# A change to a kernel

A Trainium2 kernel in raw Bass. Each change is traced through the code before it is run; then its result is given, and at the end why.

## The inputs

From the reference program:

~~~python
D_MODEL = 1024
BATCH = 1
SEQ = 512
DEPTH = 2
D_MIX = D_MODEL
W_CONV = D_MIX // 4
W_GLA = D_MIX // 4
W_MLA = D_MIX // 4
W_CFM = D_MIX // 4
SC_WIDTH = 3
GLA_HEADS = 4
GLA_DV = W_GLA // GLA_HEADS
GLA_DK = GLA_DV // 2
GLA_LOWRANK = 16
GLA_TAU = 16.0
GLA_CHUNK = 64
MLA_HEADS = 4
MLA_V_DIM = W_MLA // MLA_HEADS
MLA_NOPE = 64
MLA_ROPE = 32
MLA_Q_RANK = 256
MLA_KV_RANK = 128
ROPE_BASE = 10000.0
Q_BLOCK = 128
CFM_WIDTH = 31
D_FF = 2816
FFN_CONV_WIDTH = 3
DN_ALPHA = (2.0 * DEPTH) ** 0.25
DN_BETA = (8.0 * DEPTH) ** -0.25
EPS = 1e-5
SPLIT_SIZES = (
    W_CONV, W_CONV, W_CONV,
    GLA_HEADS * GLA_DK, GLA_HEADS * GLA_DK, W_GLA, W_GLA,
    GLA_LOWRANK, GLA_LOWRANK,
    MLA_Q_RANK, MLA_KV_RANK, MLA_ROPE,
    2 * W_CFM,
)
D_IN = sum(SPLIT_SIZES)
DEPTH_2 = 1
CTX_LEN = 256
GRID_W = 64
MIX_W = 2 * D_MODEL
SSD_HEADDIM = 64
SSD_W = 3 * MIX_W // 4
SSD_HEADS = SSD_W // SSD_HEADDIM
SSD_GROUPS = 4
SSD_HPG = SSD_HEADS // SSD_GROUPS
SSD_STATE = 128
def setup_inputs(seed=0):
    out = dict(first_inputs(seed))
    for name, value in second_inputs(seed + 1).items():
        if name != "x":
            out[name + "_2"] = value
    return out
def setup_inputs(seed=0):
    import zlib
    import numpy as np
    out = dict(_drawn_inputs(seed))
    spreads = {}
    factors = {'b_gla_a': 8.0,
     'g_gla_head': 6.704,
     'g_mla_q': 6.305,
     'g_mla_kv': 4.272,
     'g_cfm_ln': 5.17,
     'b_cfm_ln': 4.92,
     'g_branch': 3.417,
     'ctx_2': 7.158,
     'c_ctx_2': 8.0,
     'b_mod_2': 2.88,
     'norm1_w_2': 5.312,
     'norm2_w_2': 3.384,
     'conv_b_2': 21.996,
     'd_skip_2': 35.232,
     'ssd_norm_w_2': 6.205,
     'pool_scale_2': 2.799,
     'router_b_2': 6.975,
     'b1_2': 24.877,
     'b2_2': 64.0,
     'final_norm_w_2': 8.148}
    for name, (base, spread) in spreads.items():
        noise = np.random.default_rng([zlib.crc32(name.encode()), seed]).standard_normal(out[name].shape)
        drawn = base * np.exp(spread * noise) if base else spread * noise
        out[name] = jnp.asarray(drawn.astype(out[name].dtype))
    for name, factor in factors.items():
        out[name] = (out[name] * factor).astype(out[name].dtype)
    return out
~~~

## The kernel

This version passes the check below. Parts that the changes do not touch are left out, as marked.

~~~python
from contextlib import ExitStack
import numpy as np
import concourse.bass as bass
from concourse import mybir
P = 128
T = 512
TB = T // P
D = 1024
KD = D // P
DEPTH = 2
D_FF = 2816
KF = D_FF // P
# ... lines 13 to 15 left out
NOPE = 64
ROPE = 32
MIX = 256
# ... lines 19 to 23 left out
GRID_W = 64
GRID_ROWS = T // GRID_W
POOL_WINDOWS = (2, 4, 8, 16)
POOL_PAD = max(POOL_WINDOWS) // 2
# ... lines 28 to 32 left out
SSD_HEADS = GROUPS * HPG
HEAD_W = 64
SSD_W = SSD_HEADS * HEAD_W
GW = HPG * HEAD_W
XC = SSD_W // P
# ... lines 38 to 41 left out
SPLITS = 6
# ... lines 43 to 54 left out
RING = 8
TILE = 1024
TWO_PI = 2.0 * np.pi
WORK = 26016
# ... lines 59 to 74 left out
def offsets(spec, start=0):
    out, at = {}, start
# ... lines 77 to 93 left out
class Count:
    def __init__(self, key, found, prefix=()):
        self.key, self.found, self.prefix, self.n = key, found, prefix, 0
    def note(self, *name):
        self.found[self.prefix + name] = (self.key, self.n)
    def up(self, *names):
        self.n += 1
        for name in names:
            self.note(*name)
        return 1
# ... lines 104 to 107 left out
def build(nc, io, marks, found):
    with ExitStack() as ctx:
        def sb(name, shape, dt=F32):
# ... lines 111 to 113 left out
        pe_done, act_done, dve_done = sem("pe_done"), sem("act_done"), sem("dve_done")
# ... lines 115 to 118 left out
        s_bias = sem("expert_biases_loaded")
# ... lines 120 to 134 left out
        s_res = sem("residual_moved")
        s_used = sem("weight_tile_used")
        s_tile = [sem(f"weight_slot{r}_loaded") for r in range(RING)]
        bank_pairs = [ctx.enter_context(nc.psum_tensor(f"bank{i}", [P, 1024], F32)) for i in range(4)]
        banks = [bank_pairs[i // 2][:, i % 2 * 512:(i % 2 + 1) * 512] for i in range(8)]
# ... lines 140 to 144 left out
        ring = sb("ring", [P, RING, TILE])
        hT = sb("hT", [P, KD, T])
        x_at = -(-nc.sbuf_base // 32) * 32
        xT = sb("xT", [P, KD, T])
        sq = sb("sq", [P, KD, T])
        rows_sb = sb("rows", [P, NROWS])
        csil = sb("csil", [P, 16])
        modv = sb("modv", [P, 48, 2])
        gains = sb("gains", [P, 3, KD])
# ... lines 154 to 160 stand in the diff
        def const(name):
            a, n = CONST_AT[name]
            return consts[:, a:a + n]
        def col(l, name, i=0):
            a = COMMON_AT[name][0] if l is None else at_ + l * LAYER_N + LAYER_AT[name][0]
            return cols[:, a + i:a + i + 1]
        def col2(name, i=0, n=1):
            a = BLOCK2_AT[name][0] + i
            return cols[:, a:a + n]
# ... lines 170 to 173 left out
        def region(n):
            place[0] += n
            assert place[0] <= WORK, place
            return work[:, place[0] - n:place[0]]
# ... lines 178 to 217 left out
        split_parts += [nc.alloc_sbuf_tensor_at(f"split_part{2 + i}", [P, TILE], F32R,
                                                offset=x_at + 4 * (KD * T + i * TILE))[:] for i in range(4)]
# ... lines 220 to 225 left out
        y_start = place[0]
# ... lines 227 to 232 left out
        xw, xs = region(SSD_W), region(SSD_W)
# ... lines 234 to 242 left out
        b_t = sq[:, 0:GROUPS, :]
        c_t = sq[:, GROUPS:2 * GROUPS, :]
        hc = work[:, seg_at:seg_at + KD * CTX].rearrange("p (k t) -> p k t", t=CTX)
        conv_x = xw[:, 0:2 * T].rearrange("p (r t) -> p r t", t=T)
        conv_c = xs[:, 0:2 * CTX].rearrange("p (r t) -> p r t", t=CTX)
        pad_x = padc[:].rearrange("p a t -> p (a t)")[:, 0:2 * (T + 4)].rearrange("p (r t) -> p r t", t=T + 4)
# ... lines 249 to 255 stand in the diff
        pooled = work[:, xw_at + 2 * T:xw_at + 6 * T].rearrange("p (r t) -> p r t", t=T)
        pool_raw = [a[:].rearrange("p a t -> p (a t)")[:, i * T:(i + 1) * T] for a in (padc, pads) for i in range(2)]
        def squares(width):
            if width == T:
                return sq[:]
            return hT[:, 0:KD * width // T, :].rearrange("p k t -> p (k t)").rearrange("p (k t) -> p k t", t=width)
# ... lines 262 to 270 left out
        w_parts = [nc.alloc_sbuf_tensor_at(f"w_part{i}", [P, TILE], F32R, offset=x_at + 4 * i * TILE)[:] for i in range(8)]
        w_parts += [parts(f"w_part{8 + i}", 1, TILE)[:, 0, :] for i in range(2 * SPLITS - 8)]
        w_hi, w_lo = w_parts[0::2], w_parts[1::2]
        biases = parts("biases", 1, 3 * D)[:, 0, :]
# ... lines 275 to 282 left out
        biases_raw = work[:, raw_at:raw_at + 3 * D]
# ... lines 284 to 308 left out
        def when(*name):
            return marks[name][1] if marks is not None else 1
        def reached(*name):
            return (sems[marks[name][0]], marks[name][1]) if marks is not None else (pe_done, 1)
# ... lines 313 to 321 left out
        def bank_of(*name):
            return banks[marks[("bank",) + name][1] if marks is not None else 0]
        @block.sync
        def _(sp):
# ... lines 326 to 330 left out
            sp.dma_start(pos_i[64:128, :], io["positions"].to_broadcast([64, T])).then_inc(s_pos, 16)
            sp.dma_start(rows_sb[:], io["rows"].to_broadcast([P, NROWS])).then_inc(s_pos, 16)
            n_tiles = io["wstream"].shape[0]
            for n in range(n_tiles):
                if n >= RING:
                    sp.wait_ge(s_used, n + 1 - RING)
                sp.dma_start(ring[:, n % RING, :], io["wstream"][tile_at(n)]).then_inc(s_tile[n % RING], 16)
# ... lines 338 to 342 left out
            def load(e, t, signal, count):
# ... lines 344 to 349 left out
                sp.dma_start(ring[:, t % RING, :], src).then_inc(s_tile[t % RING], 16)
# ... lines 351 to 363 left out
            last = blocks_but_last(sp)
# ... lines 365 to 367 left out
            sp.wait_ge(s_put, last * 16 + 16)
# ... lines 369 to 371 left out
            sp.dma_start(io["out"].rearrange("p (k t) -> p k t", t=T), xT[:]).then_inc(s_out, 16)
            sp.wait_ge(s_out, 16)
        @block.gpsimd
        def _(pool):
# ... lines 376 to 379 left out
            did = Count("pool", found)
# ... lines 381 to 383 left out
            pool.wait_ge(pe_done, when("full", "up", DEPTH - 1, KF - 1, 1))
            pool.dma_start(hc, io["ctx"].rearrange("p (k t) -> p k t", t=CTX)).then_inc(s_ctx, 16)
            pool.wait_ge(act_done, when("norm_out", ("ln2", DEPTH - 1), KD - 1))
            pool.dma_start(residual.rearrange("p (k t) -> p k t", t=T), hT[:]).then_inc(s_res, 16)
# ... lines 388 to 394 stand in the diff
                    pool.dma_start(biases_raw[half * 32:half * 32 + 32, at:at + n], io[name]).then_inc(s_bias, 16)
            nc.gpsimd.iota(slot_row, pattern=[[P, TB]], base=T, channel_multiplier=1,
                           allow_small_or_imprecise_dtypes=True).then_inc(pool_done, did.up())
            nc.gpsimd.iota(token_row, pattern=[[P, TB]], base=-T, channel_multiplier=1,
# ... lines 399 to 404 left out
            pool.wait_ge(pe_done, when("full", "out2", KD - 1))
# ... lines 406 to 439 left out
            pool.wait_ge(dve_done, when("biases"))
# ... lines 441 to 471 left out
            last = blocks_but_last(pool)
# ... lines 473 to 476 left out
        def _(pe):
            did = Count("pe", found)
            state = {"job": 0, "tile": 0, "pending": 0, "stream": 0, "mod": 0}
            holder = [None] * 8
            def bank(*name):
                b = state["job"] % 8
                state["job"] += 1
                if holder[b] is not None:
                    pe.wait_ge(*reached("free", *holder[b]))
                holder[b] = name
                found[("bank",) + name] = ("bank", b)
                return banks[b]
            def mm(out, l, r, start, stop, *full):
                ins = nc.tensor.matmul(out, l, r, start=start, stop=stop)
                if full:
                    ins.then_inc(pe_done, did.up(("full",) + full))
                elif state["pending"]:
                    ins.then_inc(s_used, state["pending"])
                    state["pending"] = 0
            def loaded(index):
                n = state["tile"]
                state["tile"] += 1
                found[("tile", n)] = ("tile", index)
                pe.wait_ge(s_tile[n % RING], 16 * (n // RING + 1))
                return ring[:, n % RING, :]
            def tile():
                if state["stream"] == MOD_AT:
                    state["stream"] += 6 * KD
                state["stream"] += 1
                return loaded(state["stream"] - 1)
            def modulation(c):
                out = bank("mod_rows", c)
                pe.wait_ge(act_done, when("csil"))
                first = state["tile"] % RING
# ... lines 511 to 523 left out
            def modulation_turned(c):
                pe.wait_ge(act_done, when("mod_rows_kept", c))
                out = bank("mod", c)
                for i in range(4):
                    ins = nc.tensor.transpose(out[:, i * P:(i + 1) * P], mod_rows[:, c % 2, i * P:(i + 1) * P], ident)
                ins.then_inc(pe_done, did.up(("full", "mod", c)))
            def used(n=1):
                state["pending"] += n
# ... lines 532 to 557 left out
            def running(kind, tag, src, k, ready):
                if k == 0:
                    state[kind] = bank(kind, tag)
                pe.wait_ge(*reached(*ready, k))
                mm(state[kind][:], ones_d, src[:, k, :], k == 0, k == KD - 1, *((kind, tag) if k == KD - 1 else ()))
# ... lines 563 to 579 left out
            ident, ones, ones_mix, ones_d = const("ident"), const("ones"), const("ones_mix"), const("ones_d")
            norm(("in",), xT, 0, KD, ones_d)
            for l in range(DEPTH):
# ... lines 583 to 697 left out
                first = state["stream"]
# ... lines 699 to 709 left out
                def first_pair():
                    (hi0, lo0), (hi1, lo1) = split_tile(0), split_tile(1)
                    outs = [bank("up", l, 0, v) for v in range(2)]
# ... lines 713 to 729 left out
                def up(t, c, v):
                    hi, lo = split_tile(t)
                    pe.wait_ge(dve_done, when("w_lo", l, t))
                    out = bank("up", l, c, v)
                    for k in range(KD):
                        three(out, hi, lo, h_hi, h_lo, k, k, k == 0, k == KD - 1,
                              *(("up", l, c, v) if k == KD - 1 else ()))
                    did.note("split_used", l, t)
                    used()
                def down(t, p, m):
                    hi, lo = split_tile(t)
                    pe.wait_ge(dve_done, when("w_lo", l, t))
                    out = bank("down", l, p, m)
                    for c in range(8 * p, min(8 * p + 8, KF)):
                        if m == 0:
                            pe.wait_ge(dve_done, when("act_ff", l, c))
                        last = c in (8 * p + 7, KF - 1)
# ... lines 747 to 773 left out
            def turn(c):
                for kind, n, src in (("x", TB, conv_x[:, c % 2] if c < XC else b_t[:, c - XC]),
# ... lines 776 to 778 left out
                    for b in range(n):
                        ins = nc.tensor.transpose(out[:, b * P:(b + 1) * P], src[:, b * P:(b + 1) * P], ident)
                    ins.then_inc(pe_done, did.up(("full", "tok", kind, c)))
# ... lines 782 to 802 left out
            def pool_projection(g):
                w = loaded(after_conv + z_tiles + g).rearrange("p (k m) -> p k m", m=P)
                chunks(("pool", g), lambda k: w[:, k, :], lambda k: xT[:, k, :], KD)
                used()
            def gate_projection(cg, b):
                out = bank("z", cg, b)
                for k in range(KD):
                    if b == 0 and k % 2 == 0:
                        state["z", k // 2] = loaded(after_conv + 4 * cg + k // 2).rearrange("p (k n) -> p k n", n=512)
                    mm(out[:], xT[:, k, b * P:(b + 1) * P], state["z", k // 2][:, k % 2, :], k == 0, k == KD - 1,
                       *(("z", cg, b) if k == KD - 1 else ()))
                if b == TB - 1:
                    used(4)
            pool_projection(0)
            pe.wait_ge(dve_done, when("la"))
            out = bank("cs")
            for b in range(NB):
                for d, tri in enumerate((const("upto"), const("from"))):
                    a = b * DT_W + d * SSD_HEADS
                    mm(out[:, a:a + SSD_HEADS], tri, la[:, b, d * SSD_HEADS:(d + 1) * SSD_HEADS], True, True,
# ... lines 823 to 829 stand in the diff
            for s, (d, kind, b) in enumerate(SCAN):
                if kind == "c" and s in POOL_BEFORE:
                    pool_projection(POOL_BEFORE[s])
                if kind == "x":
                    c_of = lambda g: c_t[:, g, b * P:(b + 1) * P]
                    out = bank("cb", s)
                    for g in range(GROUPS):
                        mm(out[:, g * P:(g + 1) * P], b_t[:, g, b * P:(b + 1) * P], c_of(g), True, True,
# ... lines 838 to 840 left out
                    gate_projection(*divmod(s - 2 * CB, TB))
                    def segments(g):
                        pe.wait_ge(dve_done, when("seg_in", s, g))
                        for half in range(2):
                            mm(bank("seg", s, g, half)[:, 0:GW], const(("after", "before")[d]),
# ... lines 846 to 854 left out
                    for g in range(GROUPS):
                        if g == 0:
                            pe.wait_ge(dve_done, when("state", SCAN_PREV[s]))
                        mm(bank("yoff", s, g)[:, 0:GW], c_of(g), states[:, d, g * GW:(g + 1) * GW], True, True,
# ... lines 859 to 864 left out
                pe.wait_ge(dve_done, when("xw", s))
                for g in range(GROUPS):
                    src = (btok if kind == "x" else bctx)[:, b, g * P:(g + 1) * P]
                    mm(bank("st", s, g)[:, 0:GW], src, xw[:, g * GW:(g + 1) * GW], True, True, "st", s, g)
# ... lines 869 to 903 stand in the diff
            for b in range(TB):
                mm(out[:, b * EXPERTS:(b + 1) * EXPERTS], logits_t[:, b * P:(b + 1) * P], idents, True, True,
                   *(("logits",) if b == TB - 1 else ()))
            for b in range(TB):
                for half in range(2):
                    out = bank("h2t", b, half)
                    for k in range(4):
                        ins = nc.tensor.transpose(out[:, k * P:(k + 1) * P],
                                                  xT[:, half * 4 + k, b * P:(b + 1) * P], ident)
                    ins.then_inc(pe_done, did.up(("full", "h2t", b, half)))
            pe.wait_ge(dve_done, when("chosen"))
            out = bank("rank")
            for b in range(TB + 1):
                for c in range(min(b + 1, TB)):
                    mm(out[:, b * EXPERTS:(b + 1) * EXPERTS], const("before") if c == b else ones, chosen[:, c, :],
                       c == 0, c == min(b, TB - 1), *(("rank",) if (b, c) == (TB, TB - 1) else ()))
            assert state["stream"] == io["wstream"].shape[0] - PAD_TILES
            for b in range(8):
                if holder[b] is not None:
                    pe.wait_ge(*reached("free", *holder[b]))
                    holder[b] = None
            assert state["pending"] == 0
            def meta_of_slots():
                for b in range(TB):
                    ins = nc.tensor.matmul(banks[7][:, 0:4], pick[:, b, :], picks_e[:, b, :], start=b == 0,
                                           stop=b == TB - 1)
                return ins
            def x_turned(half):
                out = banks[(6, 0)[half]]
                for k in range(4):
                    ins = nc.tensor.transpose(out[:, k * P:(k + 1) * P],
                                              block_rows[:, (half * 4 + k) * P:(half * 4 + k + 1) * P], ident)
                return ins
            def first_x_of_slots(half):
                out = banks[(6, 0)[half]]
                for k in range(4):
                    c = half * 4 + k
                    for b in range(TB):
                        ins = nc.tensor.matmul(out[:, k * P:(k + 1) * P], h2[:, b, c * P:(c + 1) * P],
                                               pick_first[:, b, :].bitcast(F32), start=b == 0, stop=b == TB - 1)
                ins.then_inc(pe_done, did.up(("first_x_t", half)))
# ... lines 945 to 948 left out
            for i in range(2):
                ins = nc.tensor.matmul(banks[5][0:1, i * P:(i + 1) * P], tab[:, i:i + 1], ident, start=True, stop=True)
            ins.then_inc(pe_done, did.up(("table_turned",)))
            first_x_of_slots(1)
            pe.wait_ge(dve_done, when("picks_e"))
            for b in range(TB):
                ins = nc.tensor.matmul(banks[7][:, 0:4], pick_first[:, b, :], picks_e_first[:, b, :], start=b == 0,
                                       stop=b == TB - 1)
            ins.then_inc(pe_done, did.up(("first_meta",)))
            pe.wait_ge(dve_done, when("table"))
            pe.wait_ge(dve_done, when("first_xg_kept"))
            pe.wait_ge(dve_done, when("biases"))
            pe.wait_ge(pool_done, when("second_pick"))
            def expert_block(i, more):
                turn_did = Count("pe", found, ("moe" if more else "moe_last",))
                def bias(out, at):
                    for n in range(2):
                        ins = nc.tensor.matmul(out[n][:], sel, biases[:, at + n * 512:at + (n + 1) * 512], start=True,
                                               stop=False)
                    return ins
                def product(t, left_hi, left_lo, out, k):
                    pe.wait_ge(s_lo, i * MOE_TILES + (t + 1))
                    hi, lo = w_hi[t % SPLITS], w_lo[t % SPLITS]
                    for p, (l, r) in enumerate(((left_hi, hi), (left_hi, lo), (left_lo, hi))):
                        for n in range(2):
                            ins = nc.tensor.matmul(out[n][:], l[:, k, :], r[:, n * 512:(n + 1) * 512], start=False,
                                                   stop=(k, p) == (KD - 1, 2))
                    ins.then_inc(s_freed, 1)
                def act_turned(half):
                    pe.wait_ge(moe_dve_done, in_turn(i, "act", half, more=more))
                    for k in range(4):
                        ins = nc.tensor.transpose(banks[6 + half][:, k * P:(k + 1) * P],
# ... lines 981 to 1014 left out
            last = blocks_but_last(pe)
# ... lines 1016 to 1035 left out
        def _(act):
            did = Count("act", found)
            norms = []
            def deviation(tag, eps="eps", width=T, scale=1.0, out=None):
# ... lines 1040 to 1047 left out
                nc.scalar.activation(out, bank_of("var", tag)[:, 0:width], ACT.Sqrt, bias=const(eps),
                    scale=scale).then_inc(act_done, did.up(("free", "var", tag), ("deviation", tag)))
# ... lines 1050 to 1351 left out
            nc.scalar.activation(flat(cs), bank_of("cs")[:, 0:NB * DT_W], ACT.Copy).then_inc(act_done,
# ... lines 1353 to 1361 left out
            for s, (d, kind, b) in enumerate(SCAN):
                if s in POOL_BEFORE:
                    pool_out(POOL_BEFORE[s])
                if kind == "x":
                    i = s - 2 * CB
                    act.wait_ge(s_res, 16)
                    act.wait_ge(pe_done, when("full", "z", *divmod(i, TB)))
                    act.wait_ge(act_done, did.n)
                    nc.scalar.activation(hT[:, i, :], bank_of("z", *divmod(i, TB))[:], ACT.Copy).then_inc(act_done,
# ... lines 1371 to 1382 left out
            for i in range(Z_BESIDE):
                act.wait_ge(act_done, did.n)
                nc.scalar.activation(hT[:, i, :], hT[:, i, :], ACT.Silu).then_inc(act_done, did.up(("z_silu", i)))
            act.wait_ge(dve_done, when("pool_pads"))
            for g in range(4):
                if g >= 2:
                    act.wait_ge(dve_done, when("pooled", g - 2))
                act.wait_ge(act_done, did.n)
                nc.scalar.activation(pool_in[:, g % 2, :, POOL_PAD:POOL_PAD + GRID_W], pool_raw[g].rearrange("p (r t) -> p r t", t=GRID_W), ACT.Copy).then_inc(act_done, did.up(("pool_kept", g)))
            def row_squares(b):
                act.wait_ge(dve_done, when("gated", Z_BESIDE + b))
                act.wait_ge(act_done, did.n)
                nc.scalar.activation(sq[:, 0:3, :].rearrange("p k t -> p (k t)"), ytok[:, b, :], ACT.Square,
                    accum_out=sumsq[:, b:b + 1]).then_inc(act_done, did.up())
            for i in range(Z_BESIDE, SSD_W // 512 * TB):
                act.wait_ge(dve_done, when("gated", i - 2) if i >= Z_BESIDE + 2 else when("scan_done"))
                act.wait_ge(pe_done, when("full", "z", *divmod(i, TB)))
                act.wait_ge(act_done, did.n)
                nc.scalar.activation(zs[:, i % 2, :], bank_of("z", *divmod(i, TB))[:], ACT.Silu).then_inc(act_done,
                    did.up(("free", "z") + divmod(i, TB), ("z_silu", i)))
                if i > Z_BESIDE:
                    row_squares(i - 1 - Z_BESIDE)
            row_squares(TB - 1)
# ... lines 1406 to 1428 stand in the diff
                if b == TB // 2:
                    act.wait_ge(dve_done, when("logits_less_max"))
                    act.wait_ge(act_done, did.n)
                    nc.scalar.activation(gate, gate, ACT.Exp).then_inc(act_done, did.up(("gate_exp",)))
                for half in range(2):
                    act.wait_ge(pe_done, when("full", "h2t", b, half))
                    act.wait_ge(act_done, did.n)
                    nc.scalar.activation(h2[:, b, half * 512:(half + 1) * 512], bank_of("h2t", b, half),
                        ACT.Copy).then_inc(act_done, did.up(("h2_row", b, half), ("free", "h2t", b, half)))
            n_tiles = io["wstream"].shape[0]
            by_slot = lambda b: banks[b].rearrange("p (k s) -> p k s", s=P)
            def round_tile(i, t):
                act.wait_ge(s_tile[t % RING], i * (16 * MOE_TILES // RING) + 16 * (n_tiles // RING + t // RING + 1))
                if t >= SPLITS:
                    act.wait_ge(s_freed, i * MOE_TILES + (t + 1 - SPLITS))
                nc.scalar.activation(w_hi[t % SPLITS], ring[:, t % RING, :], ACT.Copy).then_inc(s_hi, 1)
            act.wait_ge(pe_done, when("full", "h2t", TB - 1, 1))
            act.wait_ge(dve_done, when("normed_all", ("x2",)))
            for t in range(SPLITS):
                act.wait_ge(s_tile[t % RING], 16 * (n_tiles // RING + t // RING + 1))
                nc.scalar.activation(w_hi[t % SPLITS], ring[:, t % RING, :], ACT.Copy).then_inc(s_hi, 1)
            for half in range(2):
                act.wait_ge(pe_done, when("first_x_t", half))
                nc.scalar.activation(xg_hi[:, 4 * half:4 * half + 4, :], by_slot((6, 0)[half]),
                    ACT.Copy).then_inc(act_done, did.up(("first_xg_hi", half)))
            act.wait_ge(pe_done, when("first_meta"))
            nc.scalar.activation(meta, banks[7][:, 0:4], ACT.Copy).then_inc(act_done, did.up(("first_meta_kept",)))
            act.wait_ge(dve_done, when("table"))
            act.wait_ge(pool_done, when("first_route"))
            def expert_block(i, more):
                turn_did = Count("act", found, ("moe" if more else "moe_last",))
                def sigmoid(half):
                    act.wait_ge(moe_dve_done, in_turn(i, "g_part", half, more=more))
                    nc.scalar.activation(sig, g_part, ACT.Sigmoid, scale=SWIGLU_ALPHA).then_inc(moe_act_done,
                        turn_did.up(("sig", half)))
                def round_act(half):
                    act.wait_ge(moe_pe_done, in_turn(i, "act_t", half, more=more))
                    nc.scalar.activation(act_hi[:, 4 * half:4 * half + 4, :], by_slot(6 + half),
                        ACT.Copy).then_inc(moe_act_done, turn_did.up(("act_hi", half)))
# ... lines 1468 to 1470 left out
                if more:
                    act.wait_ge(moe_pe_done, in_turn(i, "meta", more=more))
                    nc.scalar.activation(meta, banks[7][:, 0:4], ACT.Copy).then_inc(moe_act_done,
# ... lines 1474 to 1493 left out
                for n in range(2):
                    nc.scalar.activation(y_slot[:, n * 512:(n + 1) * 512], banks[4 + n], ACT.Copy,
                        scale=gate_cur).then_inc(moe_act_done, turn_did.up(("y_kept", n)))
                if more:
                    turn_did.close()
            last = blocks_but_last(act)
# ... lines 1500 to 1508 left out
        def _(dve):
# ... lines 1510 to 1628 left out
                    nc.vector.tensor_copy(qc[0:NOPE, h, :], src[0:NOPE, :]).then_inc(dve_done, did.up(("free", "qh",
                        l, h)))
# ... lines 1631 to 1945 left out
            nc.vector.tensor_tensor(wdec[:], wdec[:], dt[:], ALU.mult).then_inc(dve_done, did.up(("free", "total")))
# ... lines 1947 to 1950 left out
            for s, (d, kind, b) in enumerate(SCAN):
# ... lines 1952 to 2028 left out
                first = s < 2
# ... lines 2030 to 2033 left out
                for g in range(GROUPS):
# ... lines 2035 to 2037 left out
                    if first:
                        dve.wait_ge(dve_done, did.n)
                        nc.vector.tensor_copy(st, src).then_inc(dve_done, did.up(("free", "st", s, g), ("state", s)))
                    else:
                        dve.wait_ge(dve_done, did.n)
                        nc.vector.tensor_tensor(st, st, src, ALU.add).then_inc(dve_done, did.up(("free", "st", s, g),
                            ("state", s)))
# ... lines 2045 to 2054 left out
            def pool_window(g):
# ... lines 2056 to 2059 left out
                lo, hi = POOL_PAD - window // 2 + 1, POOL_PAD + GRID_W + window // 2 - 1
# ... lines 2061 to 2064 left out
                while 2 * half < window:
                    lo, hi = lo + half, hi - half
                    dve.wait_ge(dve_done, did.n)
                    nc.vector.tensor_tensor(pool_s[:, 1 - cur, :, lo:hi], pool_s[:, cur, :, lo - half:hi - half],
                        pool_s[:, cur, :, lo + half:hi + half], ALU.add).then_inc(dve_done, did.up())
# ... lines 2070 to 2076 left out
                nc.vector.tensor_tensor(pooled[:, g, :].rearrange("p (r t) -> p r t", t=GRID_W), pool_s[:,
                    1 - cur, :, inner], u[:, :, inner], ALU.subtract).then_inc(dve_done, did.up(("pooled", g)))
# ... lines 2079 to 2084 left out
            gated(Z_BESIDE + 2), gated(Z_BESIDE + 3)
            dve.wait_ge(act_done, when("tok_dev"))
            nc.vector.reciprocal(rs_tok[:], rs_tok[:]).then_inc(dve_done, did.up())
            for b in range(TB):
# ... lines 2089 to 2108 stand in the diff
            nc.vector.memset(logits[:, :, EXPERTS:], NO_LOGIT).then_inc(dve_done, did.up())
            nc.vector.memset(sought[:, :, TOP_K:], NO_LOGIT).then_inc(dve_done, did.up())
            nc.vector.memset(picks[:, :, :, 3:4].bitcast(F32), 0.0).then_inc(dve_done, did.up())
            dve.wait_ge(pe_done, when("full", "router"))
# ... lines 2113 to 2120 left out
            for b in range(TB):
# ... lines 2122 to 2126 left out
                nc.vector.tensor_scalar(gate[:, b, :], logits[:, b, 0:EXPERTS], top8[:, b, 0:1], None,
                    ALU.subtract).then_inc(dve_done, did.up(("logits_less_max",)))
# ... lines 2129 to 2220 left out
            for half in range(2):
                c = slice(4 * half, 4 * half + 4)
                dve.wait_ge(act_done, when("first_xg_hi", half))
                nc.vector.tensor_tensor(xg_lo[:, c, :], by_slot((6, 0)[half]), xg_hi[:, c, :].bitcast(F32),
                    ALU.subtract).then_inc(dve_done, did.up(("first_xg_kept",)))
            for t in range(SPLITS // 2, SPLITS):
                rest_of_first_tile(t)
            def expert_block(i, more):
# ... lines 2229 to 2243 left out
                def rest_of_act(half):
                    c = slice(4 * half, 4 * half + 4)
                    dve.wait_ge(moe_act_done, in_turn(i, "act_hi", half, more=more))
                    nc.vector.tensor_tensor(act_lo[:, c, :], by_slot(6 + half), act_hi[:, c, :].bitcast(F32),
                        ALU.subtract).then_inc(moe_dve_done, turn_did.up(("act_lo", half)))
# ... lines 2249 to 2261 left out
                if more:
                    for half in range(2):
                        c = slice(4 * half, 4 * half + 4)
                        dve.wait_ge(moe_act_done, in_turn(i, "xg_hi", half, more=more))
                        nc.vector.tensor_tensor(xg_lo[:, c, :], by_slot((6, 0)[half]), xg_hi[:, c, :].bitcast(F32),
                            ALU.subtract).then_inc(moe_dve_done, turn_did.up(("xg_kept", half)))
# ... lines 2268 to 2271 left out
            last = blocks_but_last(dve)
            with dve.Fori(0, last) as i:
                expert_block(i, True)
            expert_block(last, False)
            dve.wait_ge(moe_pool_done, in_turn(last, "gate_cur", more=False))
            nc.vector.tensor_scalar(last_rows, iota, row_next, None, ALU.is_equal).then_inc(dve_done,
                did.up(("last_rows",)))
            for m in range(KD):
                dve.wait_ge(pe_done, when("full", "sums", m))
                nc.vector.scalar_tensor_tensor(out=hT[:, m, :], in0=bank_of("sums", m), scalar=modv[:, 5 * KD + m, 0:1],
# ... lines 2282 to 2287 stand in the diff
for _p in range(FFN_PARTS):
    _cs = range(8 * _p + (_p > 0), min(8 * _p + 9, KF))
    FFN_SEQ += [("up", _c, _v) for _c in _cs for _v in range(2)]
# ... lines 2291 to 2295 left out
for _l in range(DEPTH):
    MOD_AT_SPOT["var", ("ln1", _l)] = _l * (len(MOD_BEHIND) + 1)
    MOD_TURNED_AT[_l, 3] = _l * (len(MOD_BEHIND) + 1)
    for _i, _t in enumerate(MOD_BEHIND):
        MOD_AT_SPOT[_l, _t] = _l * (len(MOD_BEHIND) + 1) + 1 + _i
        MOD_TURNED_AT[_l, _t + 3] = _l * (len(MOD_BEHIND) + 1) + 1 + _i
assert DEPTH * (len(MOD_BEHIND) + 1) == MOD_CHUNKS
# ... lines 2303 to 2308 left out
PAD_TILES = 5
# ... lines 2310 to 2330 left out
    full = -(-k // 8) * 8
# ... lines 2332 to 2336 left out
def layer_tiles(inp, l):
    w = inp["w_in"][l]
    zeros = lambda n: np.zeros((D, n), w.dtype)
    cut, at = {}, 0
    for name, n in (("b", 256), ("c", 256), ("h", 256), ("q", 128), ("k", 128), ("gv", 256), ("gg", 256), ("ga", 32),
                    ("cq", 256), ("ckv", 128), ("kr", 32), ("a", 256), ("gate", 256)):
        cut[name] = w[:, at:at + n]
# ... lines 2344 to 2354 left out
    up = np.zeros((P, 512), w.dtype)
# ... lines 2356 to 2387 left out
def layout(inputs):
# ... lines 2389 to 2403 left out
    return {"x": np.ascontiguousarray(inp["x"][0].T.reshape(KD, P, T).transpose(1, 0, 2).reshape(P, KD * T)),
            "positions": inp["positions"], "cols": np.concatenate(cols, 1), "consts": constants(),
            "wstream": np.concatenate(tiles, 0), "iota": np.tile(np.arange(T, dtype=np.float32), (P, 1)),
# ... lines 2407 to 2410 left out
def kernel(**inputs):
# ... lines 2412 to 2414 left out
    def program(marks):
        nc = _bacc.Bacc("TRN2", target_bir_lowering=False, num_devices=1)
        io = {n: nc.dram_tensor(f"in_{n}", a.shape, mybir.dt.from_np(a.dtype), kind="ExternalInput").ap()
              for n, a in arrays.items()}
        io["out"] = nc.dram_tensor("out_h", (P, KD * T), F32, kind="ExternalOutput").ap()
        found = {}
# ... lines 2421 to 2426 left out
~~~

## The check

Each version is built for the chip and then run in the instruction-level simulator with its race detector on. The run must end, and the outputs must be finite and agree with the reference within bounds. A version can fail by a data race, a semaphore race, a deadlock, NaN or inf, wrong values, a read of memory that it has not written, or a refusal by the build. The simulator fills memory that was never written with NaN and refuses most reads of bytes that still belong to an earlier tile.

## Change 1, to the kernel above

~~~diff
--- before.py
+++ after.py
@@ -154,7 +154,9 @@
         rstd = sb("rstd", [P, 2, T])
         turn_tables = sb("turn_tables", [P, 2, T])
         cos_t, sin_t = turn_tables[:, 0, :], turn_tables[:, 1, :]
+        padc_at = -(-nc.sbuf_base // 32) * 32
         padc = sb("padc", [P, 2, T + CFM_TAPS - 1])
+        pads_at = -(-nc.sbuf_base // 32) * 32
         pads = sb("pads", [P, 2, T + 2])
         work_at = -(-nc.sbuf_base // 32) * 32
         work = sb("work", [P, WORK])
@@ -249,7 +251,14 @@
         pad_c = pads[:].rearrange("p a t -> p (a t)")[:, 0:2 * (CTX + 4)].rearrange("p (r t) -> p r t", t=CTX + 4)
         zs = xw[:, 0:2 * T].rearrange("p (r t) -> p r t", t=T)
         sumsq = sb("sumsq", [P, TB])
-        mixed = work[:, 0:(XC + 4) * T].rearrange("p (c t) -> p c t", t=T)
+        def rounded(name, at):
+            return nc.alloc_sbuf_tensor_at(name, [P, T], F32R, offset=at)[:]
+        mixed_hi = [rounded(f"mixed_hi{k}", work_at + 4 * k * T) for k in range(MIXED)]
+        lo_at = [at + 4 * i * T for at, n in ((work_at + 4 * (y_start + TB * SSD_W), 4), (work_at + 4 * (WORK - 6 * T), 6),
+                                              (padc_at, 2), (pads_at, 2), (x_at + 4 * 6 * T, 2)) for i in range(n)]
+        mixed_lo = [rounded(f"mixed_lo{k}", at) for k, at in enumerate(lo_at)]
+        out2_hi, out2_lo = ([rounded(f"out2_{('hi', 'lo')[o]}{i}", x_at + 4 * (2 * i + o) * T) for i in range(3)]
+                            for o in range(2))
         dt_t = states[:, 0, 0:NB * P]
         pool_in = states[:, 0, 0:2 * GRID_ROWS * 80].rearrange("p (r g t) -> p r g t", r=2, g=GRID_ROWS)
         pool_s = states[:, 1, 0:2 * GRID_ROWS * 80].rearrange("p (r g t) -> p r g t", r=2, g=GRID_ROWS)
@@ -388,7 +397,7 @@
             pool.wait_ge(s_res, 16)
             pool.wait_ge(dve_done, when("gated", Z_BESIDE - 1))
             pool.dma_start(hT[:], residual.rearrange("p (k t) -> p k t", t=T)).then_inc(s_res, 16)
-            pool.wait_ge(pe_done, when("full", "yt", XC - 1))
+            pool.wait_ge(pe_done, when("full", "yt", MIXED_ORDER[-1]))
             pool.dma_start(iota, io["iota"]).then_inc(s_iota, 16)
             for half in range(2):
                 for at, name, n in ((0, "b1", 2 * D), (2 * D, "b2", D)):
@@ -823,7 +832,7 @@
                        *(("cs",) if (b, d) == (NB - 1, 1) else ()))
             mm(bank("total")[:, 0:NB * DT_W], ones, la.rearrange("p b n -> p (b n)"), True, True, "total")
             pool_projection(1)
-            for i in range(PAD_TILES):
+            for i in range(PAD_TILES - PADS_LATE):
                 loaded(io["wstream"].shape[0] - PAD_TILES + i)
                 used()
             pe.wait_ge(act_done, when("conv_out", "x", XC + 2 * GROUPS - 1))
@@ -869,35 +878,83 @@
             for i in range(Z_BESIDE, SSD_W // 512 * TB):
                 gate_projection(*divmod(i, TB))
             w = loaded(after_conv + z_tiles + 4)
+            def bank_in(b, *name):
+                if holder[b] is not None:
+                    pe.wait_ge(*reached("free", *holder[b]))
+                holder[b] = name
+                found[("bank",) + name] = ("bank", b)
+                return banks[b]
             for g in range(4):
                 pe.wait_ge(dve_done, when("pooled", g))
-                mm(bank("poolw", g)[:], w[:, g * P:(g + 1) * P], pooled[:, g, :], True, True, "poolw", g)
+                out = bank_in(4 + g, "poolw", g)
+                for t in range(0, T, MIX):
+                    mm(out[:, t:t + MIX], w[:, g * P:(g + 1) * P], pooled[:, g, t:t + MIX], True, True,
+                       *(("poolw", g) if t + MIX == T else ()))
             used()
             state["stream"] = after_conv + z_tiles + 5
             for b in range(TB):
                 pe.wait_ge(dve_done, when("ynormed", b))
-            for c in range(XC):
-                out = bank("yt", c)
+            def yt(i):
+                c = MIXED_ORDER[i]
+                out = bank_in(4 + i % 4, "yt", c)
                 for b in range(TB):
                     ins = nc.tensor.transpose(out[:, b * P:(b + 1) * P], ytok[:, b, c * P:(c + 1) * P], ident)
+                    if b == 0 and state["pending"]:
+                        ins.then_inc(s_used, state["pending"])
+                        state["pending"] = 0
                 ins.then_inc(pe_done, did.up(("full", "yt", c)))
-            for m in range(KD):
-                out = bank("out2", m)
-                for k in range(XC + 4):
-                    if k % 8 == 0:
-                        w = tile().rearrange("p (k m) -> p k m", m=P)
-                    if m == 0:
-                        pe.wait_ge(act_done, when("mixed", k))
-                    mm(out[:], w[:, k % 8, :], mixed[:, k, :], k == 0, k == XC + 3,
-                       *(("out2", m) if k == XC + 3 else ()))
-                    if k % 8 == 7:
-                        used()
-                if m > 0:
-                    running("var", ("x2",), sq, m - 1, ("square", ("x2",)))
-            running("var", ("x2",), sq, KD - 1, ("square", ("x2",)))
+            def out2_var(m):
+                pe.wait_ge(*reached("square", ("x2",), m))
+                mm(state["var"][:], ones_d, sq[:, m, :], m == 0, m == KD - 1, *((("var", ("x2",))) if m == KD - 1 else ()))
+            def out2_products(half, outs, j, i):
+                k, n = MIXED_ORDER[i], half * MIXED + i
+                pe.wait_ge(act_done, when("out2_hi", n))
+                pe.wait_ge(dve_done, when("out2_lo", n))
+                if half == 0 and j == 0:
+                    pe.wait_ge(dve_done, when("mixed", k))
+                hi, lo = (a[n % 3][:, j * P:(j + 1) * P] for a in (out2_hi, out2_lo))
+                last = i == MIXED - 1
+                mm(outs[j][:], hi, mixed_hi[k], i == 0, False)
+                mm(outs[j][:], lo, mixed_hi[k], False, False)
+                mm(outs[j][:], hi, mixed_lo[k], False, last,
+                   *(("out2", 4 * half + j) if last else ("out2_used", n) if j == 3 else ()))
+                if j == 3:
+                    did.note("out2_used", n)
+            base = state["stream"]
+            yt(TURN_AHEAD)
+            for half in range(2):
+                outs = [bank_in(4 * half + j, "out2", 4 * half + j) for j in range(4)]
+                if half == 1:
+                    state["var"] = bank_in(0, "var", ("x2",))
+                for i, k in enumerate(MIXED_ORDER):
+                    if i % 8 == 0:
+                        assert state["tile"] % 4 == 0
+                        found[("out2_tiles", half, i // 8)] = ("tile", state["tile"])
+                        for j in range(4):
+                            loaded(base + 2 * (4 * half + j) + k // 8)
+                    if i < MIXED - 2:
+                        for j in range(4):
+                            out2_products(half, outs, j, i)
+                    if i == 7:
+                        used(4)
+                    if half == 0 and i + TURN_AHEAD + 1 < MIXED:
+                        yt(i + TURN_AHEAD + 1)
+                    if half == 1 and i in (4, 6, 8, 10):
+                        out2_var((i - 4) // 2)
+                for j in range(4):
+                    for i in (MIXED - 2, MIXED - 1):
+                        out2_products(half, outs, j, i)
+                used(4)
+            state["stream"] = base + 2 * KD
+            for m in range(4, KD):
+                out2_var(m)
+            state["job"] = 1
             w = tile().rearrange("p (k m) -> p k m", m=P)
             columns(("router",), w, lambda k: xT[:, k, :], EXPERTS, T, ("norm_out", ("x2",)))
             used()
+            for i in range(PAD_TILES - PADS_LATE, PAD_TILES):
+                loaded(io["wstream"].shape[0] - PAD_TILES + i)
+                used()
             pe.wait_ge(dve_done, when("logits_t"))
             pe.wait_ge(pool_done, when("idents"))
             out = bank("logits")
@@ -1406,23 +1463,46 @@
             act.wait_ge(act_done, did.n)
             nc.scalar.activation(rs_tok[:], sumsq[:], ACT.Sqrt, bias=const("eps2"),
                 scale=1.0 / SSD_W).then_inc(act_done, did.up(("tok_dev",)))
-            for g in range(4):
-                act.wait_ge(pe_done, when("full", "poolw", g))
-                act.wait_ge(act_done, did.n)
-                nc.scalar.activation(mixed[:, XC + g, :], bank_of("poolw", g)[:], ACT.Copy, scale=col2("pool_scale",
-                    g)).then_inc(act_done, did.up(("free", "poolw", g), ("mixed", XC + g)))
-            for c in range(XC):
-                act.wait_ge(pe_done, when("full", "yt", c))
-                act.wait_ge(act_done, did.n)
-                nc.scalar.activation(mixed[:, c, :], bank_of("yt", c)[:], ACT.Copy, scale=col2("ssd_norm_w",
-                    c)).then_inc(act_done, did.up(("free", "yt", c), ("mixed", c)))
-            act.wait_ge(s_bias, 64)
-            act.wait_ge(dve_done, when("biases_cleared"))
-            nc.scalar.activation(biases[0:64, :], biases_raw[0:64, :], ACT.Copy).then_inc(act_done, did.up(("biases_hi",)))
-            for k in range(KD):
+            def round_out2(n):
+                half, i = divmod(n, MIXED)
+                k, first = MIXED_ORDER[i], when("out2_tiles", half, i // 8)
+                for j in range(4):
+                    act.wait_ge(s_tile[(first + j) % RING], 16 * ((first + j) // RING + 1))
+                if n >= 3:
+                    act.wait_ge(pe_done, when("out2_used", n - 3))
+                r = first % RING
+                nc.scalar.activation(out2_hi[n % 3].rearrange("p (j m) -> p j m", m=P),
+                    ring[:, r:r + 4, k % 8 * P:(k % 8 + 1) * P], ACT.Copy).then_inc(act_done, did.up(("out2_hi", n)))
+            def round_mixed(i):
+                k = MIXED_ORDER[i]
+                name, scale = (("poolw", k - XC), col2("pool_scale", k - XC)) if k >= XC else (("yt", k),
+                    col2("ssd_norm_w", k))
+                act.wait_ge(pe_done, when("full", *name))
+                nc.scalar.activation(mixed_hi[k], bank_of(*name)[:], ACT.Copy, scale=scale).then_inc(act_done,
+                    did.up(("mixed_hi", k)))
+            def square_out(k):
                 act.wait_ge(dve_done, when("mixer_out", k))
                 nc.scalar.activation(sq[:, k, :], hT[:, k, :], ACT.Square).then_inc(act_done, did.up(("square",
                     ("x2",), k)))
+            for g in range(4):
+                act.wait_ge(pe_done, when("full", "z", *divmod(SSD_W // 512 * TB - 1, TB)))
+                round_mixed(g)
+                if g < 3:
+                    round_out2(g)
+            for n in range(2 * MIXED):
+                if n + TURN_AHEAD < MIXED:
+                    round_mixed(n + TURN_AHEAD)
+                if n + 3 < 2 * MIXED:
+                    round_out2(n + 3)
+                if n == MIXED - 2:
+                    act.wait_ge(s_bias, 64)
+                    act.wait_ge(dve_done, when("biases_cleared"))
+                    nc.scalar.activation(biases[0:64, :], biases_raw[0:64, :], ACT.Copy).then_inc(act_done,
+                        did.up(("biases_hi",)))
+                if n in (MIXED + 3, MIXED + 5, MIXED + 7, MIXED + 9):
+                    square_out((n - MIXED - 3) // 2)
+            for k in range(4, KD):
+                square_out(k)
             deviation(("x2",), "eps2")
             shifted(("x2",), xT, xT, KD, lambda k: modv[:, 3 * KD + k, 0:1])
             for b in range(TB):
@@ -2089,20 +2169,50 @@
                 dve.wait_ge(dve_done, did.n)
                 nc.vector.tensor_scalar(ytok[:, b, :], ytok[:, b, :], rs_tok[:, b:b + 1], None,
                     ALU.mult).then_inc(dve_done, did.up(("ynormed", b)))
-            dve.wait_ge(pe_done, when("full", "yt", XC - 1))
-            nc.vector.memset(biases.bitcast(F32), 0.0).then_inc(dve_done, did.up(("biases_cleared",)))
-            for m in range(KD):
-                if m == 0:
-                    dve.wait_ge(s_res, 32)
-                if m == 1:
+            def rest_of_out2(n):
+                half, i = divmod(n, MIXED)
+                k, first = MIXED_ORDER[i], when("out2_tiles", half, i // 8)
+                r = first % RING
+                dve.wait_ge(act_done, when("out2_hi", n))
+                nc.vector.tensor_tensor(out2_lo[n % 3].rearrange("p (j m) -> p j m", m=P),
+                    ring[:, r:r + 4, k % 8 * P:(k % 8 + 1) * P],
+                    out2_hi[n % 3].bitcast(F32).rearrange("p (j m) -> p j m", m=P), ALU.subtract).then_inc(dve_done,
+                    did.up(("out2_lo", n)))
+            def rest_of_mixed(i):
+                k = MIXED_ORDER[i]
+                name, scale = (("poolw", k - XC), col2("pool_scale", k - XC)) if k >= XC else (("yt", k),
+                    col2("ssd_norm_w", k))
+                dve.wait_ge(act_done, when("mixed_hi", k))
+                nc.vector.scalar_tensor_tensor(out=mixed_lo[k], in0=bank_of(*name)[:], scalar=scale,
+                    in1=mixed_hi[k].bitcast(F32), op0=ALU.mult, op1=ALU.subtract).then_inc(dve_done,
+                    did.up(("mixed", k), ("free",) + name))
+            def mixer_out(m):
+                dve.wait_ge(pe_done, when("full", "out2", m))
+                nc.vector.scalar_tensor_tensor(out=hT[:, m, :], in0=bank_of("out2", m)[:], scalar=modv[:, 2 * KD + m,
+                    0:1], in1=hT[:, m, :], op0=ALU.mult, op1=ALU.add).then_inc(dve_done, did.up(("free", "out2", m),
+                    ("mixer_out", m)))
+            dve.wait_ge(dve_done, did.n)
+            for g in range(4):
+                rest_of_mixed(g)
+                if g < 3:
+                    rest_of_out2(g)
+            dve.wait_ge(s_res, 32)
+            for n in range(2 * MIXED):
+                if n + TURN_AHEAD < MIXED:
+                    rest_of_mixed(n + TURN_AHEAD)
+                if n + 3 < 2 * MIXED:
+                    rest_of_out2(n + 3)
+                if n == MIXED - TURN_AHEAD:
+                    dve.wait_ge(pe_done, when("full", "yt", MIXED_ORDER[-1]))
+                    nc.vector.memset(biases.bitcast(F32), 0.0).then_inc(dve_done, did.up(("biases_cleared",)))
+                if n in (MIXED + 1, MIXED + 2, MIXED + 3, MIXED + 4):
+                    mixer_out(n - MIXED - 1)
+                if n == MIXED + 8:
                     dve.wait_ge(act_done, when("biases_hi"))
                     nc.vector.tensor_tensor(biases[32:64, :], biases_raw[32:64, :], biases[32:64, :].bitcast(F32),
                         ALU.subtract).then_inc(dve_done, did.up(("biases",)))
-                dve.wait_ge(pe_done, when("full", "out2", m))
-                dve.wait_ge(dve_done, did.n)
-                nc.vector.scalar_tensor_tensor(out=hT[:, m, :], in0=bank_of("out2", m)[:], scalar=modv[:, 2 * KD + m,
-                    0:1], in1=hT[:, m, :], op0=ALU.mult, op1=ALU.add).then_inc(dve_done, did.up(("free", "out2", m),
-                    ("mixer_out", m)))
+            for m in range(4, KD):
+                mixer_out(m)
             rms_scaled(("x2",), xT, hT, lambda k: gains[:, 2, k:k + 1])
             dve.wait_ge(pe_done, when("full", "out2", KD - 1))
             dve.wait_ge(dve_done, did.n)
@@ -2282,6 +2392,10 @@
                     in1=hT[:, m, :], op0=ALU.mult, op1=ALU.add).then_inc(dve_done, did.up(("summed", m),
                     ("free", "sums", m)))
             rms_scaled(("final",), xT, hT, lambda k: col2("final_w", k))
+MIXED = XC + 4
+MIXED_ORDER = list(range(XC, XC + 4)) + list(range(8, XC)) + list(range(8))
+TURN_AHEAD = 4
+PADS_LATE = 3
 MOD_AT = DEPTH * (len(PROJ) + 4 + KD + 2 * KF + -(-KF // 8) * KD)
 FFN_PARTS = -(-KF // 8)
 FFN_SEQ = []
~~~

### Trace

1. Hunks in order:
   - Addresses `padc_at` and `pads_at` are taken before the two allocations.
   - `mixed` becomes 16 F32R pairs, `mixed_hi` in `work` and `mixed_lo` over five places. `out2_hi` and `out2_lo` are three slots each, inside xT.
   - The gpsimd wait for the turned y moves to `MIXED_ORDER[-1]`.
   - Pad tiles are split between two places (`PADS_LATE`).
   - On the PE, `bank_in` names banks by hand, poolw and yt go to banks 4 to 7, and out2 runs in two halves of four banks with three products each. The x2 variance goes to bank 0.
   - ACT gains `round_out2`, `round_mixed` and `square_out`.
   - DVE gains `rest_of_out2`, `rest_of_mixed` and `mixer_out`.
   - Constants: MIXED is 16 (XC is 1536/128 = 12), and MIXED_ORDER is 12 to 15, 8 to 11, 0 to 7.

2. Are the sizes of `mixed_lo` right? The list counts 4+6+2+2+2 = 16 places. Places 12 and 13 lie in pads, which has 2*514 = 1028 words against 1024 needed. Places 10 and 11 lie in padc, which needs the same 1024. Places 14 and 15 are xT rows 6 and 7. The `out2` slots use xT rows 0 to 5 (index 2*i+o, at most 5). The two xT uses do not overlap.

3. Is xT still being read when it is overwritten? The last readers are the gate projections. ACT waits `when("full", "z", *divmod(SSD_W // 512 * TB - 1, TB))` before its first `round_mixed`. DVE writes `mixed_lo` only after `mixed_hi`, and `out2_lo` only after `out2_hi`. PSUM writes land in issue order, so the last z count covers all earlier PE reads of xT. That wait closes it. Pads and padc held `pool_raw`, which ACT copied earlier; what DVE did there is partly left out.

4. Are all yt transposes issued? `yt(TURN_AHEAD)` is yt(4), then i = 0 to 10 in half 0 issue yt(5) to yt(15). That is positions 4 to 15, k = 8 to 11 and 0 to 7. yt(4) takes bank 4, whose holder is poolw 0. It is freed by `rest_of_mixed(0)`, which DVE does in its opening loop. Positions 8 and 12 take bank 4 after the free of yt at 4 and 8.
   On ACT, `round_mixed(n + 4)` precedes `round_out2(n + 3)`. Trip n = 0 needs yt(4), issued first. Trip n = 1 needs yt(5), issued by PE after i = 0's products, which need out2_hi 0 and out2_lo 0 from the opening loop. `round_out2(3)` needs out2_used 0. These also come from i = 0, so half 0 proceeds.

5. Weight tiles in half 0: tiles t0 to t0+3 at i = 0, t0+4 to t0+7 at i = 8. At i = 7, `used(4)` leaves 4 pending and yt(12), issued at i = 7, posts it on its first transpose. Half 1 needs t0+8 to t0+11, which sit in the freed slots, so `round_out2(16)` can run. Whether `assert state["tile"] % 4 == 0` holds depends on left-out counts.

6. Slots of `out2_hi`: `if n >= 3: act.wait_ge(pe_done, when("out2_used", n - 3))`. For n = 18 this is out2_used 15, noted at the end of half 0 with j = 3, i = 15. For n = 19 it is out2_used 16, which is the j = 3 product of half 1, i = 0. So ACT can run no further than `round_out2(18)` until PE has issued half 1's first products.

7. What stands in front of those products on PE? At the start of half 1, `outs` takes banks 4 to 7, held by yt at positions 12 to 15. These are freed by `rest_of_mixed(12)` to `(15)`, DVE trips n = 8 to 11. Then comes `state["var"] = bank_in(0, "var", ("x2",))`, still before `for i, k in enumerate(MIXED_ORDER)`. `holder[0]` is ("out2", 0), set in half 0, so PE executes a wait for ("free", "out2", 0). The question is whether DVE can reach that increment.

8. The increment is in `mixer_out(0)`: `did.up(("free", "out2", m), ("mixer_out", m))`. It is called under `if n in (MIXED + 1, ...)`, as mixer_out(n - 17), so first at n = 17. DVE's trip order is:
   - n = 15: `rest_of_out2(18)`, which needs out2_hi 18. ACT gives it after out2_used 15, so it passes.
   - n = 16: `rest_of_out2(19)`, which waits `when("out2_hi", 19)`.
   - n = 17: `rest_of_out2(20)`, and only then `mixer_out(0)`.

   out2_hi 19 is ACT's `round_out2(19)`, in ACT's trip n = 16. It waits for out2_used 16.

9. Does the chain close? PE waits for mixer_out(0). DVE, in order, is held at out2_lo 19, before mixer_out(0). ACT is held at out2_hi 19. PE's out2_used 16 comes after its own wait. Each is a wait in an in-order stream, and no other printed line names ("free", "out2", 0). Could a smaller count release PE early? `reached` gives the DVE count of mixer_out(0) itself, which is larger than that of out2_lo 19 and 20, and DVE has one counter for both. So no.

10. Might PE not wait, because `holder[0]` was cleared? `holder` is set to None only in the loop after `rank`, far later. `bank_in(0, "out2", 0)` sets it in half 0. The wait is real in the marked build.

11. Remaining places, briefly. out2 left operands are [P,128] F32R and right ones [P,512], one bank each, with start only on `hi` at i = 0 and one group per bank. The first pass of ACT and DVE writes F32R from a Copy and from a subtract, which is what the expert tiles already do. `scalar_tensor_tensor` reads one PSUM input only. ACT reads the bank first and DVE after `mixed_hi`, and PE reuses it after the DVE free, so no two engines share a bank there. The biases memset at n = 12 waits for the last yt, position 15, which PE issues at i = 10. Products i = 10 need out2_lo 10 from trip n = 7 and mixed 10 from trip n = 6, both before that, so this wait does not hang. Where biases and `raw_at` lie against `mixed_lo` is left out.

12. Weighing: the cycle PE (free out2 0), DVE (out2_hi 19), ACT (out2_used 16) follows on every schedule, since it does not depend on timing. No certain earlier fault was found among the printed lines; the tile assert and the left-out addresses are only possible ones. The forecast is that half 0 finishes and the run then stalls at the entry to half 1.

Verdict before the run: it deadlocks (chance of passing: 4 in 100).

### Result

The version deadlocked.

~~~text
DeadlockException: Deadlock detected!
simulate(): machine quiescent with 19 timeline(s) still parked — deadlock:
  core 0 I-1260: parked on SemWait { wait: SyncWait { sync_type: semaphore, id: 100, ant_name: Some("pe_done"), wait_mode: sem_ge_imm, wait_value: Some(723), wait_reg: None }, receive_overhead_ns: 35 }
  core 0 I-13166: parked on SemWait { wait: SyncWait { sync_type: semaphore, id: 100, ant_name: Some("pe_done"), wait_mode: sem_ge_imm, wait_value: Some(705), wait_reg: None }, receive_overhead_ns: 8 }
  core 0 I-17884: parked on SemWait { wait: SyncWait { sync_type: semaphore, id: 101, ant_name: Some("act_done"), wait_mode: sem_ge_imm, wait_value: Some(1036), wait_reg: None }, receive_overhead_ns: 7 }
[cut]
~~~

## Trying a fix

Steps 7 to 9 already found this cycle. In the message `pe_done` 705 is out2_used 16, the wait of `round_out2(19)`, and 723, 18 increments later, is ("full", "out2", 7). `act_done` 1036 is likely out2_hi 19. The rest is cut. Bank 0 must be claimed at its first use, `out2_var(0)`.

~~~diff
--- before.py
+++ after.py
@@ -905,4 +905,6 @@
                 ins.then_inc(pe_done, did.up(("full", "yt", c)))
             def out2_var(m):
+                if m == 0:
+                    state["var"] = bank_in(0, "var", ("x2",))
                 pe.wait_ge(*reached("square", ("x2",), m))
                 mm(state["var"][:], ones_d, sq[:, m, :], m == 0, m == KD - 1, *((("var", ("x2",))) if m == KD - 1 else ()))
@@ -925,6 +927,4 @@
             for half in range(2):
                 outs = [bank_in(4 * half + j, "out2", 4 * half + j) for j in range(4)]
-                if half == 1:
-                    state["var"] = bank_in(0, "var", ("x2",))
                 for i, k in enumerate(MIXED_ORDER):
                     if i % 8 == 0:
~~~

`out2_var(0)` now claims bank 0 after half 1's products 0 to 4. These release out2_hi up to 23, so DVE passes `rest_of_out2(20)` to `mixer_out(0)` and ACT passes `round_out2(22)` to `square_out(0)`. The later three squares need out2_used 21, 23 and 25, each already issued. No count changes. The remaining risk is a fault in half 1 or later that the stall hid, such as an overlap at a left-out address; half 0 ran without one reported. Chance of passing: 83 in 100.

The patched version passed the check.

The run confirms that half 1 gets past its entry and that no second fault appears; the patched version was not run on a chip. The patch cures the fault. It drops no wait, adds none and gives up no overlap. "Bank 0 must be claimed at its first use" is too strong: placing `mixer_out(0)` ahead of `rest_of_out2(19)` on DVE also opens the cycle on paper. Naming 705 and 723 outright rests on left-out counts.

## Why change 1 failed

The rule comes from the code: each stream issues in order, and a wait that stands ahead of its own cause, directly or through other streams, never ends. Before the change, `bank` took banks in rotation. The variance's bank had last held a yt, which ACT had freed before the first out2 group could finish, and DVE's `mixer_out` increments had no weight rounding in front of them. A chip would hang too.

The trace in hindsight. Steps 6 to 9 decided it, and they hold. Step 5's tile assert, step 3's `pool_raw` reads and step 11's place of the biases rested on left-out lines. The assert held, since the failing version was built and ran. The patched version's run met no simulator error at the other two. The trace named no certain second fault, and the run showed none.

To carry over. When a change makes one engine wait for another's bank release, check that the releasing call stands, in its own stream, before every wait that depends on work the first engine issues after that bank wait.
